# A change to a kernel

A Trainium2 kernel in Tile. Each change is traced through the code before it is run; then its result is given, and at the end why.

## The inputs

From the reference program:

~~~python
D_MODEL = 1024
BATCH = 1
SEQ = 512
DEPTH = 1
GRID_W = 64
CTX_LEN = 256
EPS = 1e-6
N_MOD = 6
SSD_EXPAND = 2
D_SSD = SSD_EXPAND * D_MODEL
SSD_HEADDIM = 64
SSD_HEADS = D_SSD // SSD_HEADDIM
SSD_GROUPS = 4
SSD_HPG = SSD_HEADS // SSD_GROUPS
SSD_STATE = 128
SSD_CONV = 3
SSD_CHUNK = 128
D_BC = SSD_GROUPS * SSD_STATE
D_XBC = D_SSD + 2 * D_BC
DT_MIN = 1e-3
DT_MAX = 1e-1
ATT_HEADS = 16
ATT_KV_HEADS = 4
ATT_GROUP = ATT_HEADS // ATT_KV_HEADS
ATT_HEADDIM = 64
WINDOW = 128
ATT_BLOCK = 128
D_Q = ATT_HEADS * ATT_HEADDIM
D_KV = ATT_KV_HEADS * ATT_HEADDIM
ROPE_BASE = 10000.0
D_FF = 2816
FFN_CONV = 3
N_BRANCH = 2
Z0 = 0
XBC0 = Z0 + D_SSD
DT0 = XBC0 + D_XBC
Q0 = DT0 + 2 * SSD_HEADS
K0 = Q0 + D_Q
V0 = K0 + D_KV
G0 = V0 + D_KV
D_IN = G0 + N_BRANCH * D_MODEL
DEPTH_2 = 4
N_MIXERS = 3
N_SGU_LAYERS = (DEPTH_2 + 2) // 3
N_RWKV_LAYERS = (DEPTH_2 + 1) // 3
N_MLA_LAYERS = DEPTH_2 // 3
RMS_EPS = 1e-6
SGU_WIDTH = 2 * D_MODEL
SGU_CHUNK = 128
SGU_GROUPS = 8
MLA_ROPE = 64
def setup_inputs(seed=0):
    out = dict(first_inputs(seed))
    for name, value in second_inputs(seed + 1).items():
        if name != "x":
            out[name + "_2"] = value
    return out
def setup_inputs(seed=0):
    import zlib
    import numpy as np
    out = dict(_drawn_inputs(seed))
    spreads = {}
    factors = {'ctx': 3.501,
     'b_mod': 4.769,
     'norm1_g': 3.985,
     'norm2_g': 3.273,
     'ssd_conv_b': 8.0,
     'ssd_d': 26.944,
     'ssd_norm_g': 6.044,
     'att_sink': 8.0,
     'ffn_conv_b': 8.0,
     'ctx_2': 4.617,
     'c_ctx_2': 2.815,
     'sgu_gain_2': 8.0,
     'sgu_b_s_2': 8.0,
     'rwkv_w_lora1_2': 4.47,
     'rwkv_w_lora2_2': 4.64,
     'rwkv_a0_2': 8.0,
     'rwkv_k_k_2': 8.0,
     'rwkv_k_a_2': 8.0,
     'rwkv_ln_gain_2': 8.0,
     'rwkv_ln_bias_2': 8.0,
     'mla_q_norm_2': 8.0,
     'mla_kv_norm_2': 8.0,
     'mla_w_uq_2': 3.778,
     'mla_qk_gain_q_2': 8.0,
     'mla_qk_gain_k_2': 8.0}
    for name, (base, spread) in spreads.items():
        noise = np.random.default_rng([zlib.crc32(name.encode()), seed]).standard_normal(out[name].shape)
        drawn = base * np.exp(spread * noise) if base else spread * noise
        out[name] = __import__('jax').numpy.asarray(drawn.astype(out[name].dtype))
    for name, factor in factors.items():
        out[name] = (out[name] * factor).astype(out[name].dtype)
    return out
~~~

## The kernel

This version passes the check below. Parts that the changes do not touch are left out, as marked.

~~~python
from contextlib import ExitStack
from itertools import chain
import numpy as np
import concourse.bass as bass
import concourse.tile as tile
from concourse import mybir
F32 = mybir.dt.float32
F32R = mybir.dt.float32r
BF16 = mybir.dt.bfloat16
AF = mybir.ActivationFunctionType
ALU = mybir.AluOpType
PSUM = bass.MemoryType.PSUM
DRAM = bass.MemoryType.DRAM
AX = mybir.AxisListType
P = 128
D = 1024
L = 512
LC = 256
# ... lines 19 to 25 left out
class Core:
    def __init__(self, ctx, tc, A):
        self.ctx, self.tc, self.nc, self.A = ctx, tc, tc.nc, A
        self.const = ctx.enter_context(tc.tile_pool(name="const", bufs=1))
        self.modp = ctx.enter_context(tc.tile_pool(name="modp", bufs=1))
        self.dram = ctx.enter_context(tc.tile_pool(name="dram", bufs=1, space=DRAM))
        self.sm = ctx.enter_context(tc.tile_pool(name="sm", bufs=2))
# ... lines 33 to 38 left out
        self.ident = self.const.tile([P, P], F32, name="ident")
        nc.sync.dma_start(self.ident, A["c_ident"])
# ... lines 41 to 49 left out
    def open_ps(self, ctx, g=4, m=4, w=0, side="left"):
        mk = lambda n, b: ctx.enter_context(self.tc.tile_pool(name=self.nm(n), bufs=b, space=PSUM, side=side))
        self.pg, self.pm = mk("pg", g), mk("pm", m)
        if w:
            self.pw = mk("pw", w)
    def nm(self, s):
        self.uid += 1
        return f"{s}_{self.uid}"
    def w(self, src, shape):
# ... lines 59 to 71 left out
        if i % 3 in self.pool_w:
            nc.gpsimd.tensor_tensor(lo, raw, hi.bitcast(F32), op=ALU.subtract)
        else:
            nc.vector.tensor_tensor(lo, raw, hi.bitcast(F32), op=ALU.subtract)
# ... lines 76 to 81 left out
    def split(self, hi, lo, src, k=0):
# ... lines 83 to 87 left out
        nc.vector.tensor_tensor(lo, src, hi.bitcast(F32), op=ALU.subtract)
    def mod(self, wsrc, bias, conds, outs, mul=1.0, add=0.0, gain=None):
# ... lines 90 to 101 left out
        for acc, out in zip(accs, outs):
            hi, lo = (self.mp.tile([P, D], F32R, tag="mraw", bufs=2, name=self.nm("mpart")) for _ in range(2))
            nc.scalar.activation(hi, acc, AF.Copy)
            nc.gpsimd.tensor_tensor(lo, acc, hi.bitcast(F32), op=ALU.subtract)
            row = self.dram.tile([1, D], F32, name=self.nm("mrow"))
            for half in range(2):
                sl = slice(half * L, half * L + L)
# ... lines 109 to 114 left out
            nc.vector.tensor_tensor(out, out, bias, op=ALU.add)
# ... lines 116 to 130 left out
    def mod_pe(self, pool, wsrc, bias, conds, outs, add=0.0, gain=None):
        nc = self.nc
        pv = [self.pg.tile([P, L], F32, tag="g", name=self.nm("pmv")) for _ in range(2)]
        for k2 in range(0, KD, 2):
# ... lines 135 to 139 left out
            for k in range(2):
                for w in (hi, lo):
                    for j in range(2):
                        nc.tensor.matmul(pv[j][0:4, :], conds[:, k2 + k, :], w[:, k, j * L:(j + 1) * L],
                                         start=k2 + k == 0 and w is hi, stop=k2 + k == KD - 1 and w is lo)
        row = pool.tile([P, D], F32, tag="mrow", bufs=2, name=self.nm("mrow"))
        pt = self.pg.tile([P, KD, 4], F32, tag="g", name=self.nm("pmt"))
        nc.vector.tensor_copy(row[0:4, 0:L], pv[0][0:4, :])
        nc.scalar.activation(row[0:4, L:D], pv[1][0:4, :], AF.Copy)
        for fb in range(KD):
            nc.tensor.transpose(pt[:, fb, :], row[0:4, fb * P:(fb + 1) * P], self.ident[0:4, 0:4])
        for c, out in enumerate(outs):
            nc.vector.scalar_tensor_tensor(out, pt[:, :, c], add, bias, op0=ALU.add, op1=ALU.add)
            nc.vector.tensor_tensor(out, pt[:, :, 2 + c], out, op=ALU.add)
            if gain is not None:
                nc.vector.tensor_tensor(out, out, gain, op=ALU.mult)
    def ss_add(self, acc, b, first, pool, scale=1.0, eng=None, tag="t1"):
        nc = self.nc
        if first:
            nc.scalar.activation(acc, b, AF.Square, scale=scale)
            return
        sq = pool.tile([P, b.shape[-1]], F32, tag=tag, bufs=2, name=self.nm("sq"))
        nc.scalar.activation(sq, b, AF.Square, scale=scale)
        (eng or nc.vector).tensor_tensor(acc, acc, sq, op=ALU.add)
# ... lines 164 to 169 left out
    def rms_rows(self, blocks, n, width, pool, eng=None):
        acc = pool.tile([P, n], F32, tag=f"t0{n}", bufs=1, name=self.nm("ssa"))
# ... lines 172 to 183 left out
    def rows(self, r, nt):
        nc = self.nc
        out = self.pm.tile([P, nt, P], F32, tag="m", name=self.nm("prs"))
        for j in range(nt):
            self.last_row = nc.tensor.transpose(out[:, j, :], r[:, j:j + 1].to_broadcast([P, P]), self.ident)
        return out.rearrange("p a b -> p (a b)")
    def norm_mod(self, blocks, n, s1, sh, pool, tag, keep=None, dst=None, rs=None):
        nc = self.nc
        if rs is None:
            rs = self.rms_rows(blocks, n, D, pool)
        out = []
        for fb in range(KD):
            t = pool.tile([P, n], F32, tag="t2", bufs=2, name=self.nm("nt"))
            nc.vector.scalar_tensor_tensor(t, blocks[fb], s1[:, fb:fb + 1], rs, op0=ALU.mult, op1=ALU.mult)
            if keep is not None:
                nc.scalar.activation(keep[fb], t, AF.Identity, bias=sh[:, fb:fb + 1])
# ... lines 200 to 205 left out
            nc.scalar.activation(hi, t, AF.Identity, bias=sh[:, fb:fb + 1])
            self.last_lo = nc.vector.scalar_tensor_tensor(lo, t, sh[:, fb:fb + 1], hi.bitcast(F32), op0=ALU.add, op1=ALU.subtract)
            out.append((hi, lo))
        return out
    def gemm(self, ps, w, X, f0, n0=0, n=None, fw=P, k0=0, first=True, last=True):
# ... lines 211 to 221 left out
def sgu_values(K, pool, X, nt, wv, fcs, vs, ssq, outer=(), nv=8):
    nc = K.nc
    for fc in fcs:
# ... lines 225 to 227 left out
        for ts in jobs:
            ps = {t: K.pg.tile([P, 256], F32, tag="g", name=K.nm("pv")) for t in ts}
# ... lines 230 to 234 left out
            for t in ts:
                nc.scalar.activation(vt[:, t, :], ps[t], AF.Gelu_apprx_tanh)
                junk = pool.tile([P, 256], F32, tag="junk", bufs=2, name=K.nm("junk"))
                nc.scalar.activation(junk, vt[:, t, :], AF.Square, accum_out=ssq[:, t, fc:fc + 1])
        vs.append(vt)
def sgu_rest(K, pool, x, n, X, vs, ssq, wuz, wout, gain, ws, bs, gate, done=None):
    nc = K.nc
    nt = n // P
    F = 2 * D
    ss = pool.tile([P, nt], F32, tag="ss", name=K.nm("ss"))
    nc.vector.reduce_sum(ss, ssq, axis=AX.X)
    rs = K.rs_small(ss, nt, F)
    for t in range(nt):
        for fc in range(8):
            nc.vector.tensor_scalar(vs[fc][:, t, :], vs[fc][:, t, :], rs[:, t:t + 1], None, op0=ALU.mult)
    S = []
# ... lines 251 to 289 left out
T = L + LC
CH = 64
NS = T // CH
class Rwkv:
    def __init__(self, K, ctx, W):
        self.K, self.W, self.c_h = K, W, ExitStack()
        nc, tc = K.nc, K.tc
        self.keep = keep = ctx.enter_context(tc.tile_pool(name="rk", bufs=1, side="right"))
        for n in ("mu", "w0", "a0", "k_k", "k_a", "ln_gain", "ln_bias", "r_k", "bones2", "rmask"):
# ... lines 299 to 308 left out
    def shift(self, pool, x, r, s1, sh, lat):
        K, nc = self.K, self.K.nc
        n, c0 = (L, LC + 2) if lat else (LC, 1)
        K.norm_mod(x, n, s1, sh, pool, "h", keep=[h[:, c0:c0 + n] for h in self.h], rs=K.rows(r, n // P))
        for i, (h, xx) in enumerate(zip(self.h, self.xx)):
            s = pool.tile([P, n], F32, tag="s" if lat else "t2", bufs=2, name=K.nm("sh"))
            (nc.vector if i % 2 else nc.gpsimd).tensor_tensor(s, h[:, c0 - 1:c0 - 1 + n], h[:, c0 + 1:c0 + 1 + n], op=ALU.add)
            nc.vector.scalar_tensor_tensor(xx[:, c0 - 1:c0 - 1 + n], s, 0.5, h[:, c0:c0 + n], op0=ALU.mult, op1=ALU.subtract)
    def run(self, ctx, ctx_shift, XD, xc_in, gates):
        K, W = self.K, self.W
# ... lines 319 to 321 left out
        FE = [[[dp.tile([P, NS, P], F32, name=f"fe{hp}_{d}{j}") for j in range(2)] for d in range(2)] for hp in range(8)]
        TD = [dp.tile([64, NS, 4, CH], F32, name=f"td{hp}") for hp in range(8)]
        RD = [dp.tile([P, T], F32, name=f"rd{hp}") for hp in range(8)]
        ZD = [dp.tile([P, T], F32, name=f"zd{hp}") for hp in range(8)]
        VT = [dp.tile([T, D], F32, name=f"vt{d}") for d in range(2)]
        XZ = [dp.tile([P, T + 1], F32, name=f"xz{k}") for k in range(KD)]
        gam = self.keep.tile([P, 16, NS], F32, name="gam")
        bon = self.keep.tile([P, 8, NS, 2], F32, name="bon")
        with ExitStack() as c1:
            xa = c1.enter_context(tc.tile_pool(name="rxa", bufs=1))
            K.open_w(c1, 2, 3)
            with ExitStack() as c2:
                K.open_ps(c2)
                X, lo1 = _rwkv_project(K, c2, xa, self.h, self.xx, ctx_shift, W, RD, XZ, VT)
# ... lines 336 to 338 left out
            K.pw = c_s.enter_context(tc.tile_pool(name="rpw", bufs=1, space=PSUM, side="right"))
            with ExitStack() as c2:
# ... lines 341 to 343 left out
                late = _rwkv_features(K, xa, pool, ri, X, W, lo1, RD, FE, TD, gam, bon, XZ, ZD)
        K.pool_w = (2,)
# ... lines 346 to 349 left out
        with ExitStack() as c2:
            pool0 = c2.enter_context(tc.tile_pool(name="rs0", bufs=1, side="right"))
            ps = c2.enter_context(tc.tile_pool(name="rsp", bufs=1, space=PSUM))
            rest = _rwkv_scan(K, (pool0, pool), ps, W, FE, TD, VT, ZD, O, gam, bon, late)
        c_i.close()
        K.open_w(ctx, 2, 2, side="right")
        keep = c_xc.enter_context(tc.tile_pool(name="xc", bufs=1, side="right"))
# ... lines 357 to 359 left out
        with ExitStack() as c3:
# ... lines 361 to 373 left out
            X = []
# ... lines 375 to 408 left out
CT, LT = slice(0, LC), slice(LC, T)
def _rwkv_proj(K, X, wsrc, l0=LC + 1, last=False):
# ... lines 411 to 414 left out
        K.gemm(pc, w, X, 0, 0, LC, k0=4 * a, first=a == 0, last=a == 1)
        mm = K.gemm(pl, w, X, 0, l0, L, k0=4 * a, first=a == 0, last=a == 1)
    return (pc, pl, mm) if last else (pc, pl)
def _rwkv_project(K, ctx, xa, h, xx, ctx_shift, W, RD, XZ, VT):
# ... lines 419 to 422 left out
    ALL, XC, XL = slice(0, T + 1), slice(0, LC), slice(LC + 1, T + 1)
    def mixed(i, fb, sl=ALL):
        a = pool.tile([P, TP - 2], F32, tag="xm", bufs=2, name=K.nm("xm"))[:, sl]
        hs = slice(sl.start + 1, sl.stop + 1)
# ... lines 427 to 434 left out
    def part(i, fb, X, sl):
# ... lines 436 to 438 left out
        (nc.vector if fb % 2 else nc.gpsimd).tensor_tensor(lo, a, hi.bitcast(F32), op=ALU.subtract)
    def lora(i, fn):
        X = [variant(4 + i, k, pool) for k in range(KD)]
# ... lines 442 to 446 left out
        for d in range(2):
            rows, oth = slice(d * 64, d * 64 + 64), slice(64 - d * 64, 128 - d * 64)
            s = lo1[i][d]
            nc.scalar.activation(s[rows], t[rows], AF.Copy)
            nc.vector.tensor_tensor(s[oth], t[rows], s[rows].bitcast(F32), op=ALU.subtract)
# ... lines 452 to 461 left out
    def r_parts(sl, c0):
        n = sl.stop - sl.start
        ps = [K.pg.tile([P, n], F32, tag="g", name=K.nm("pr")) for _ in range(NFIRST)]
        for a in range(2):
            ws = [K.w(W["w_in"][0, fb, a], [P, 4, P]) for fb in range(NFIRST)]
            for k in range(4):
                x = [t[:, c0:c0 + n] for t in XR[a * 4 + k]]
# ... lines 469 to 491 left out
    for fb in range(8):
# ... lines 493 to 495 left out
        for d in range(2):
# ... lines 497 to 502 left out
            for q in range(2):
                pt = K.pm.tile([P, 3, P], F32, tag="m", name=K.nm("pvt"))
                for t in range(3):
                    nc.tensor.transpose(pt[:, t, :], o[:, (q * 3 + t) * P:(q * 3 + t + 1) * P], K.ident)
                v = pool.tile([P, 3, P], F32, tag="vo", bufs=2, name=K.nm("vo"))
                if q:
                    nc.scalar.activation(v, pt, AF.Copy)
                else:
                    nc.vector.tensor_copy(v, pt)
                nc.sync.dma_start(VT[d][q * 384:(q + 1) * 384, fb * P:(fb + 1) * P].rearrange("(t p) f -> p t f", p=P), v)
    return XK, lo1
def _rwkv_features(K, xa, gpool, ipool, X, W, lo1, RD, FE, TD, gam, bon, XZ, ZD):
# ... lines 515 to 528 left out
    rmask = pool.tile([P, NS, CH], F32, name="rmask")
    nc.gpsimd.memset(rmask, 1.0)
    nc.gpsimd.memset(rmask[:, :, 0:1], 0.0)
    TL = [K.dram.tile([96, 32, 32], F32, name=K.nm("tl")) for _ in range(8)]
    TV = [K.dram.tile([48, 32, 32], F32, name=K.nm("tv")) for _ in range(8)]
    MD = K.dram.tile([8, 2, NS, 2, 2, 32, 32], F32, name=K.nm("md"))
    tt = ipool.tile([64, NS, 4, CH], F32, name="tt")
    nc.gpsimd.memset(tt[32:64, :, :, 0:32], 0.0)
    def keys(hp):
# ... lines 538 to 543 left out
        sq = gpool.tile([P, T], F32, tag="th", bufs=3, name=K.nm("sq"))
        nc.scalar.activation(sq, k, AF.Square, scale=nkk_v[:, hp:hp + 1])
        ps = K.pm.tile([P, 12], F32, tag="m", name=K.nm("pkk"))
        for t in range(6):
            nc.tensor.matmul(ps[:, 2 * t:2 * t + 2], sq[:, t * P:(t + 1) * P], W["bones2"], start=True, stop=True)
        rs = K.rs_small(ps, 12, 1.0, 1e-12)
        nc.gpsimd.tensor_copy(sq.rearrange("p (c o) -> p c o", o=64), rs.rearrange("p (c o) -> p c o", o=1).to_broadcast([P, 12, 64]))
        nkk = pool.tile([P, T], F32, tag="nkk", bufs=2, name=K.nm("nkk"))
        for sl in (slice(0, L), slice(L, T)):
            n = sl.stop - sl.start
            pk = K.pm.tile([P, n], F32, tag="m", name=K.nm("pkt"))
            for t in range(n // P):
                t0 = sl.start + t * P
                nc.tensor.transpose(pk[:, t * P:(t + 1) * P], sq[:, t0:t0 + P], K.ident)
            nc.vector.scalar_tensor_tensor(nkk[:, sl], k[:, sl], nkk_v[:, hp:hp + 1], pk, op0=ALU.mult, op1=ALU.mult)
        return k, r, nkk
    def direction(hp, d, k, r, nkk, l2):
        ds_ = slice(d * CH, (d + 1) * CH)
        def lora(i, bias, tag, bufs):
            src = lo1[i][d]
            o = gpool.tile([P, T], F32, tag=tag, bufs=bufs, name=K.nm("th"))
            for sl in (CT, LT):
# ... lines 566 to 570 left out
                nc.scalar.activation(dst if d == 0 else dst[:, ::-1], p, AF.Tanh, bias=bias, scale=0.5)
# ... lines 572 to 575 left out
        parts = (slice(0, T),) if d == 0 else (CT, LT)
        chunks = lambda t: t.rearrange("p (a b) -> p a b", b=CH)
        e2 = lora(0, w0h[:, d, hp:hp + 1], "th", 3)
        nc.scalar.activation(e2, e2, AF.Identity, bias=ncc, scale=-CC)
        nc.vector.tensor_tensor_scan(e2, rmask.rearrange("p a b -> p (a b)"), e2, 0.0, ALU.mult, ALU.add)
        e1 = pool.tile([P, NS, CH + 1], F32, tag="e1", bufs=2, name=K.nm("e1"))
        nc.gpsimd.memset(e1[:, :, 0:1], 1.0)
        e23 = chunks(e2)
        nc.scalar.activation(e1[:, :, 1:CH + 1], e23, AF.Exp)
        nc.scalar.activation(e2, e2, AF.Exp, scale=-1.0)
        nc.gpsimd.tensor_copy(gam[:, hp * 2 + d, :], e1[:, :, CH])
        a = lora(1, a0h[:, d, hp:hp + 1], "ak", 4)
        a3 = chunks(a)
        ra, bk = (pool.tile([P, NS, P], F32, tag=n, bufs=2, name=K.nm(n)) for n in ("ra", "bk"))
        for sl in parts:
            q = slice(sl.start // CH, sl.stop // CH)
            n3, r3 = chunks(nkk[:, sl]), chunks(r[:, sl])
            if d:
                n3, r3 = n3[:, ::-1, ::-1], r3[:, ::-1, :]
# ... lines 595 to 601 stand in the diff
                for h in range(2):
                    rows = slice(h * 64, h * 64 + 64)
                    mm = nc.tensor.matmul(pM[rows, c, :], bk[rows, q + c, 0:64], ra[rows, q + c, 64:128], start=True, stop=True)
            for c in range(2):
                last = nc.scalar.activation(mt[c][:, q:q + n, :], pM[:, :, 32 * c:32 * c + 32], AF.Copy)
        for h in range(2):
            for b_ in range(2):
                r0 = h * 64 + 32 * b_
                nc.sync.dma_start(MD[hp, b_, :, d, h].rearrange("c s t -> s c t"), mt[b_][r0:r0 + 32])
        nc.scalar.activation(a, a, AF.Identity, bias=ka1[:, hp:hp + 1], scale=ka2[:, hp:hp + 1])
        for sl in parts:
            q = slice(sl.start // CH, sl.stop // CH)
            r3 = chunks(r[:, sl])
            nc.gpsimd.tensor_tensor(a[:, sl], a[:, sl], rv(k, sl), op=ALU.mult)
            if d:
                nc.vector.tensor_tensor(ra[:, q, 0:64], r3[:, ::-1, :], e1[:, q, 1:CH + 1][:, :, ::-1], op=ALU.mult)
            else:
                nc.vector.tensor_tensor(ra[:, q, 0:64], r3, e1[:, q, 1:CH + 1], op=ALU.mult)
        nc.sync.dma_start(FE[hp][d][0], ra)
        nc.gpsimd.tensor_tensor(bk[:, :, 64:128], a3, e23, op=ALU.mult)
        nc.sync.dma_start(FE[hp][d][1], bk)
        return mt[1], a, (mm, last)
    def bonus(hp, r, aks):
        kds = aks[0]
        for sl in (CT, LT):
            nc.gpsimd.tensor_tensor(kds[:, sl], kds[:, sl], aks[1][:, sl][:, ::-1], op=ALU.add)
        nc.vector.scalar_tensor_tensor(kds, kds, W["r_k"][:, hp:hp + 1], r, op0=ALU.mult, op1=ALU.mult)
# ... lines 629 to 635 stand in the diff
            yield from _rwkv_inverse(K, ipool, mts[p], TL[p], TV[p], tt, TD[p])
    mts, done = {}, []
    nxt = keys(0)
    for hp in range(8):
        k, r, nkk = nxt
        l2 = K.w(W["lora2"][hp], [P, 4, P])
        if hp < 7:
            nxt = keys(hp + 1)
        d0 = direction(hp, 0, k, r, nkk, l2)
        with K.tc.issue_after(d0[2][0].ins), K.tc.issue_after(d0[2][1].ins):
            for _ in inverses(hp):
                pass
        d1 = direction(hp, 1, k, r, nkk, l2)
        mts[hp], aks, _ = zip(d0, d1)
# ... lines 650 to 656 stand in the diff
    for k in range(KD):
        a = gpool.tile([P, T], F32, tag="ak", bufs=4, name=K.nm("xz"))
        nc.sync.dma_start(a[:, CT], XZ[k][:, CT])
        nc.sync.dma_start(a[:, LT], XZ[k][:, LC + 1:T + 1])
        hi = xa.tile([P, T + 1], F32R, tag="xvh", bufs=8, name=K.nm("xzh"))
        lo = xa.tile([P, T + 1], F32R, tag="xvl", bufs=8, name=K.nm("xzl"))
        K.split(hi[:, 0:T], lo[:, 0:T], a)
        X.append((hi, lo))
    for hp in range(8):
        pc, pl = _rwkv_proj(K, X, W["w_in"][3, hp], LC)
        o = gpool.tile([P, T], F32, tag="th", bufs=3, name=K.nm("zo"))
        for sl, p in ((CT, pc), (LT, pl)):
# ... lines 669 to 673 left out
def _rwkv_diagonal(K, pool, MD, TL, TV, i):
    nc = K.nc
    lm = pool.tile([P, 32, 32], F32, tag="lm", bufs=2, name=K.nm("lm"))
    nc.sync.dma_start(lm, MD.rearrange("p b c d h s t -> (p b c d h) s t")[i * P:(i + 1) * P])
    lw = pool.tile([P, 32, 32], F32, tag="lw", bufs=2, name=K.nm("lw"))
    nc.gpsimd.memset(lw, 0.0)
    nc.gpsimd.memset(lw.rearrange("l s t -> l (s t)")[:, ::33], 1.0)
    for u in range(31, 0, -1):
        tm = pool.tile([P, 16, 17], F32, tag="tm", bufs=2, name=K.nm("tm"))
        tv = tm.rearrange("l a b -> l (a b)")[:, 0:u * (32 - u)].rearrange("l (a b) -> l a b", a=u)
        nc.vector.tensor_tensor(tv, lm[:, 0:u, u:u + 1].to_broadcast([P, u, 32 - u]),
                                lw[:, u:u + 1, u:32].to_broadcast([P, u, 32 - u]), op=ALU.mult)
        nc.vector.tensor_tensor(lw[:, 0:u, u:32], lw[:, 0:u, u:32], tv, op=ALU.add)
    lt = lm
    nc.scalar.activation(lt.rearrange("l t s -> l s t"), lw, AF.Copy)
    u0 = i * P
    while u0 < (i + 1) * P:
        hp, u = divmod(u0, 96)
        n = min(96 - u, (i + 1) * P - u0)
        l0 = u0 - i * P
        nc.sync.dma_start(TL[hp][u:u + n], lw[l0:l0 + n])
        if u < 48:
            m = min(48 - u, n)
            nc.scalar.dma_start(TV[hp][u:u + m], lt[l0:l0 + m])
        u0 += n
def _rwkv_inverse(K, pool, mts, tl, tv, tt, td):
# ... lines 700 to 703 left out
    v1 = pool.tile([P, NS, 2, 32], F32, tag="v1", bufs=1, name=K.nm("v1"))
# ... lines 705 to 707 left out
    for q in (0, 6):
        for h in range(2):
            rows = slice(h * 64, h * 64 + 32)
            pq = K.pw.tile([P, 6, 2, 32], F32, tag="w", name=K.nm("pq"))
# ... lines 712 to 717 left out
            pw = K.pw.tile([P, 6, 2, 32], F32, tag="w", name=K.nm("pw"))
            for c in range(6):
                for d in range(2):
                    nc.tensor.matmul(pw[0:32, c, d, :], qs[32:64, c, d, :], tt[32:64, q + c, d * 2 + h, 32:64], start=True, stop=True)
            nc.scalar.activation(tt[0:32, q:q + 6, h::2, 32:64], pw[0:32], AF.Copy)
            yield
    nc.sync.dma_start(td, tt)
def _rwkv_scan(K, pools, psum, W, FE, TD, VT, ZD, O, gam, bon, late):
# ... lines 726 to 729 left out
    def prepare(n, hp, seg, out):
        pool = pools[n % 2]
        st = slice(seg * 4, seg * 4 + 4)
# ... lines 733 to 746 left out
        for d in range(2):
            v = VT[d][seg * 256:seg * 256 + 256, hp * P:(hp + 1) * P].rearrange("(i p) f -> p i f", p=CH)
# ... lines 749 to 752 left out
        for d in range(2):
            ks = pools[1].tile([P, 4, P], F32, tag="ks", bufs=2, name=K.nm("ks"))
            pb = psum.tile([P, 4, P], F32, tag="pb", name=K.nm("pb"))
            gc = gam[:, hp * 2 + d, seg * 4:seg * 4 + 4].rearrange("p (c o) -> p c o", o=1)
            nc.gpsimd.tensor_tensor(ks, kb[:, :, d, :], gc.to_broadcast([P, 4, P]), op=ALU.mult)
            for i in range(4):
                nc.tensor.transpose(pb[:, i, :], ks[:, i, :], K.ident)
            nc.scalar.activation(bk[:, :, d, :], pb, AF.Copy)
# ... lines 761 to 771 left out
    def chunk(hp, seg, i, tiles, y):
# ... lines 773 to 776 left out
        pz, py = (c2[0:64, a:a + 4].rearrange("p (d h) v -> p d h v", d=2) for a in (0, 4))
# ... lines 778 to 789 left out
        for d in range(2):
            gc = gam[:, hp * 2 + d, seg * 4 + i:seg * 4 + i + 1]
            for h in range(2):
                rows = slice(h * 64, h * 64 + 64)
# ... lines 794 to 804 left out
    outs, tiles, ys, ahead = [], {}, {}, [iter(()), iter(())]
# ... lines 806 to 809 left out
    for step in range(4 * 12 + 2):
        for q in range(2):
# ... lines 812 to 815 left out
            if i == 0:
                cur = tiles[q] = tiles.pop((hp, seg))
                for h in range(2):
                    rows = slice(h * 64, h * 64 + 64)
# ... lines 820 to 836 left out
            for _ in ahead[q]:
                pass
            y = ys[q]
            if seg == 0:
                jobs = [(y, y, 0)]
            elif seg == 1:
                ysv[hp] = y
                continue
            else:
                jobs = [(ysv[hp], y, LC), (y, ysv[hp], LC + 256)]
            for y0, y1, t0 in jobs:
                outs.append(lambda a=(hp, y0, y1, t0): _rwkv_out(K, pool, W, *a, VT, ZD, O, bon))
    return outs
# ... lines 850 to 882 stand in the diff
    nc.vector.scalar_tensor_tensor(b, pv[:, 0], W["ln_gain"][:, hp:hp + 1], b, op0=ALU.mult, op1=ALU.add)
    nc.gpsimd.tensor_tensor(O[hp][:, t0:t0 + 256], b, z, op=ALU.mult)
NGATES = 12
def mla(K, x, xc, rows, c_xc, mods, W):
    nc, tc = K.nc, K.tc
    (scl, scc), (shl, shc), (gate,) = mods
    dp = K.dram
    ZD = [dp.tile([P, L], F32, name=f"mz{h}") for h in range(16)]
    OD = [dp.tile([P, L], F32, name=f"mo{h}") for h in range(16)]
    with ExitStack() as cx:
        keep = cx.enter_context(tc.tile_pool(name="mk", bufs=1))
        kr = (keep.tile([P, T], F32R, name="krh"), keep.tile([P, T], F32R, name="krl"))
        ssr = keep.tile([P, 6], F32, name="ssr")
        c_in = ExitStack()
        def rope(pool, dst_f, src):
            sw = pool.tile([P, L], F32, tag="sw", bufs=1, name=K.nm("sw"))
# ... lines 899 to 904 left out
        with ExitStack() as c1:
# ... lines 906 to 908 left out
            XC = K.norm_mod(xc, LC, scc, shc, pool, "c", rs=K.rows(rows[0], 2))
# ... lines 910 to 917 left out
            tmp = c_in.enter_context(tc.tile_pool(name="mt", bufs=1, side="right"))
            zp = c_z.enter_context(tc.tile_pool(name="mx", bufs=1, side="right"))
            XL = [tuple(zp.tile([P, L], F32R, name=f"xl{i}{k}") for i in range(2)) for k in range(KD)]
            K.norm_mod(x, L, scl, shl, pool, "l", rs=K.rows(rows[1], 4), dst=XL)
            def normed(blocks, g, dst, n, n0, width):
                rs = K.rms_rows(blocks, n, width, pool)
                for i, b in enumerate(blocks):
                    t = pool.tile([P, n], F32, tag="t2", bufs=2, name=K.nm("cn"))
                    nc.vector.scalar_tensor_tensor(t, b, g[:, i:i + 1], rs, op0=ALU.mult, op1=ALU.mult)
# ... lines 927 to 938 left out
            for X, sl in ((XC, CT), (XL, LT)):
# ... lines 940 to 942 left out
                nc.scalar.activation(sqr[0:64, sl], p, AF.Square)
# ... lines 944 to 981 left out
        if True:
# ... lines 983 to 985 left out
            psum = c2.enter_context(tc.tile_pool(name="mhp", bufs=1, space=PSUM))
# ... lines 987 to 1020 left out
def mla_out(K, pool, src, wdram, a, x, gate):
    nc = K.nc
    X = []
# ... lines 1024 to 1035 left out
def _mla_heads(K, pool, vpool, tmp, W, cqn, kvn, ssr, rope, made):
    nc = K.nc
    SC = 192.0 ** -0.5
    for hp in range(8):
# ... lines 1040 to 1045 left out
        nc.scalar.activation(sqr, p, AF.Square)
# ... lines 1047 to 1050 left out
        for q, n in ((qp, "qp"), (qrf, "qr")):
            S = [pool.tile([P, L], F32R, tag=f"{n}{hh}", bufs=2, name=K.nm(n)) for hh in range(2)]
            for hh in range(2):
                rows, oth = slice(hh * 64, hh * 64 + 64), slice(64 - hh * 64, 128 - hh * 64)
                nc.scalar.activation(S[hh][rows], q[rows], AF.Copy)
                nc.vector.tensor_tensor(S[hh][oth], q[rows], S[hh][rows].bitcast(F32), op=ALU.subtract)
            QR.append(S)
        yield
        for hh in range(2):
            h = hp * 2 + hh
            rows = slice(hh * 64, hh * 64 + 64)
# ... lines 1062 to 1064 left out
            sq = tmp.tile([P, L], F32, tag="sq", bufs=1, name=K.nm("sq"))
            nc.scalar.activation(sq, p, AF.Square)
            nc.gpsimd.tensor_tensor(sq[rows], sq[rows], sqr[rows], op=ALU.add)
            qnx = (pool.tile([P, L], F32R, tag="qnh", bufs=2, name=K.nm("qnh")), pool.tile([P, L], F32R, tag="qnl", bufs=2, name=K.nm("qnl")))
            nc.scalar.activation(qnx[0], p, AF.Copy, scale=W["gqn"])
            nc.vector.scalar_tensor_tensor(qnx[1], p, W["gqn"], qnx[0].bitcast(F32), op0=ALU.mult, op1=ALU.subtract)
            yield
            pq = K.pm.tile([P, 4], F32, tag="m", name=K.nm("pssq"))
            for t in range(4):
                tt = slice(t * P, (t + 1) * P)
                nc.tensor.matmul(pq[:, t:t + 1], sq[:, tt], K.ones[:, 0:1], start=True, stop=True)
# ... lines 1076 to 1085 left out
            for sl in (CT, LT):
# ... lines 1087 to 1089 left out
                nc.scalar.activation(sk[:, sl], p, AF.Square)
                nc.scalar.activation(knx[0][:, sl], p, AF.Copy, scale=W["gkn"])
                nc.vector.scalar_tensor_tensor(knx[1][:, sl], p, W["gkn"], knx[0][:, sl].bitcast(F32), op0=ALU.mult, op1=ALU.subtract)
# ... lines 1093 to 1101 left out
            for t0, nt in ((0, 4), (4, 2)):
                prx = K.pm.tile([P, nt, P], F32, tag="m", name=K.nm("prx"))
                for t in range(nt):
                    nc.tensor.transpose(prx[:, t, :], rk[:, t0 + t:t0 + t + 1].to_broadcast([P, P]), K.ident)
                nc.scalar.activation(rkb[:, t0 * P:(t0 + nt) * P], prx.rearrange("p a b -> p (a b)"), AF.Copy)
            if hh == 0:
                yield
                vx = tuple(vpool[0].tile([P, 6, 256], F32R, tag=n, bufs=2, name=K.nm(n)) for n in ("vh", "vl"))
                for t in range(6):
                    p = K.pg.tile([P, 256], F32, tag="g", name=K.nm("pv"))
# ... lines 1112 to 1115 left out
                    nc.vector.tensor_tensor(vx[1][:, t, :], p, vx[0][:, t, :].bitcast(F32), op=ALU.subtract)
# ... lines 1117 to 1120 left out
def _mla_scores(K, pool, psum, h, operands, kr, Ps):
    nc = K.nc
    qnx, qp, qr, knx, vx, rqs, rqn, rkb = operands
    rows = slice((h % 2) * 64, (h % 2) * 64 + 64)
    for t in range(4):
        tt = slice(t * P, (t + 1) * P)
# ... lines 1127 to 1138 left out
        nc.scalar.activation(sc, sc, AF.Exp, bias=nb, scale=rqs[:, t:t + 1], accum_out=den)
# ... lines 1140 to 1144 left out
def _mla_values(K, pool, psum, h, operands, Ps, ZD, OD):
# ... lines 1146 to 1150 left out
    for kt in range(6):
        pt = psum.tile([P, 4, P], F32, tag="t", bufs=2, name=K.nm("pt"))
        for t in range(4):
            nc.tensor.transpose(pt[:, t, :], Ps[t][:, kt * P:(kt + 1) * P], K.ident)
        px = (pool.tile([P, L], F32R, tag="pth", bufs=2, name=K.nm("pth")), pool.tile([P, L], F32R, tag="ptl", bufs=2, name=K.nm("ptl")))
        ptf = pt.rearrange("p a b -> p (a b)")
        nc.scalar.activation(px[0], ptf, AF.Copy)
        nc.vector.tensor_tensor(px[1], ptf, px[0].bitcast(F32), op=ALU.subtract)
        vsl = slice((h % 2) * P, (h % 2) * P + P)
# ... lines 1160 to 1169 left out
def attention(K, XL, XC, W, GD, AD, steps):
    nc, tc = K.nc, K.tc
    with ExitStack() as cx:
        pool = cx.enter_context(tc.tile_pool(name="at", bufs=1))
        psum = cx.enter_context(tc.tile_pool(name="atp", bufs=1, space=PSUM))
# ... lines 1175 to 1199 left out
        def keys(i, src, sl):
            for hh in range(2):
                rows = slice(hh * 64, hh * 64 + 64)
                for half in range(2):
                    nc.scalar.activation(kh[2 * i + hh][half * 64:half * 64 + 64, sl], src[rows], AF.Copy)
                nc.vector.tensor_tensor(kl[i][rows, sl], src[rows], kh[2 * i + hh][rows, sl].bitcast(F32), op=ALU.subtract)
# ... lines 1206 to 1215 left out
        for t in range(6):
            X, t0 = (XC, t * P) if t < 2 else (XL, (t - 2) * P)
            p = K.pg.tile([P, 256], F32, tag="g", name=K.nm("pv"))
            for k in range(KD):
                xk = (X[k][0][:, t0:t0 + P], X[k][1][:, t0:t0 + P])
# ... lines 1221 to 1223 left out
            nc.vector.tensor_tensor(v[:, t, :, 64:128], p4, v[:, t, :, 0:64].bitcast(F32), op=ALU.subtract)
        def fill():
            def queries(blk):
# ... lines 1227 to 1231 left out
                for hh in range(2):
                    rows, oth = slice(hh * 64, hh * 64 + 64), slice(64 - hh * 64, 128 - hh * 64)
                    s = pool.tile([P, L], F32R, tag=f"q{hh}", bufs=3, name=K.nm("qs"))
                    nc.scalar.activation(s[rows], q[rows], AF.Copy)
                    nc.vector.tensor_tensor(s[oth], q[rows], s[rows].bitcast(F32), op=ALU.subtract)
# ... lines 1237 to 1253 left out
        def scores(blk, hh, Ps, nbs, rds):
            kp, rows = blk // 4, slice(hh * 64, hh * 64 + 64)
# ... lines 1256 to 1258 left out
            for t in range(4):
# ... lines 1260 to 1262 left out
                tt = slice(t * P, (t + 1) * P)
                ws = slice(LC + lo * P, LC + hi * P)
                pw = ps[:, 1, 0:nw]
                nc.tensor.matmul(ps[:, 0, 256:512], q[:, tt], kh[kv][:, CT], start=True, stop=False)
                nc.tensor.matmul(ps[:, 0, 256:512], q[rows, tt], kl[kp][rows, CT], start=False, stop=True)
                nc.tensor.matmul(pw, q[:, tt], kh[kv][:, ws], start=True, stop=False)
                nc.tensor.matmul(pw, q[rows, tt], kl[kp][rows, ws], start=False, stop=False)
# ... lines 1270 to 1275 left out
                nc.vector.reduce_max(mx, s, axis=AX.X)
# ... lines 1277 to 1279 left out
                nc.scalar.activation(pr[:, 0:LC + nw], s, AF.Exp, bias=nb, scale=0.125, accum_out=rds[:, t:t + 1])
                Ps.append(pr)
                yield
        def values(blk, hh, Ps, nbs, rds):
# ... lines 1284 to 1286 left out
            def product(kt, c0, n, ph, pl):
                jobs = [(po[:, c0:c0 + n], v[:, kt, kv, :], ph), (po[0:64, c0:c0 + n], v[:, kt, kv, 0:64], pl)]
# ... lines 1289 to 1291 left out
            nc.scalar.activation(es, nbs, AF.Exp, bias=sink[:, head:head + 1])
# ... lines 1293 to 1295 left out
            for kt in (0, 2, 3, 4, 5, 1):
                ts = range(4) if kt < 2 else range(max(kt - 3, 0), min(kt, 4))
                n = len(ts) * P
                pt = K.pm.tile([P, 4, P], F32, tag="m", name=K.nm("pt"))
                for j, t in enumerate(ts):
                    c = kt if kt < 2 else kt - max(t - 1, 0)
                    nc.tensor.transpose(pt[:, j, :], Ps[t][:, c * P:(c + 1) * P], K.ident)
                ptf = pt.rearrange("p a b -> p (a b)")[:, 0:n]
# ... lines 1304 to 1306 left out
                nc.vector.tensor_tensor(pl, ptf, ph.bitcast(F32), op=ALU.subtract)
# ... lines 1308 to 1313 left out
            for t in range(4):
                nc.tensor.transpose(prd[0:64, t, :], rds[:, t:t + 1].to_broadcast([P, 64]), K.ident)
# ... lines 1316 to 1358 left out
def ssd_steps(K, XL, XC, W, keep, tmp, S):
# ... lines 1360 to 1378 left out
    S.update(cw=cw, cb=cb, ng=ng, db=db, mk=mk, dtT=dtT, dd=dd, laT=laT, ex=ex, wd=wd)
# ... lines 1380 to 1387 left out
    for X, sl in ((XC, CT), (XL, LT)):
# ... lines 1389 to 1392 left out
    pt = K.pm.tile([P, 6, 64], F32, tag="m", name=K.nm("pdtT"))
    for t in range(6):
        nc.tensor.transpose(pt[:, t, :], raw[:, t * P:(t + 1) * P], K.ident[0:64, 0:64])
    x = laT
    nc.vector.tensor_tensor(x, pt, dbias.to_broadcast([P, 6, 64]), op=ALU.add)
# ... lines 1398 to 1434 left out
    nc.vector.tensor_tensor(dd, dtT[:, :, 0:32], dtT[:, :, 32:64], op=ALU.subtract)
def ssd(K, XL, XC, W, V, YD, ssy):
    nc, tc = K.nc, K.tc
    with ExitStack() as cx:
        pool = cx.enter_context(tc.tile_pool(name="ss", bufs=1))
        psum = cx.enter_context(tc.tile_pool(name="ssp", bufs=1, space=PSUM))
        nc.vector.memset(ssy, 0.0)
        cur = {}
        for _ in _ssd_project(K, pool, XL, XC, W, V, 0, cur):
            pass
        for g in range(4):
            nxt, zs = {}, []
            fill = _chain(_ssd_gate(K, pool, XL, W, g, zs), _ssd_project(K, pool, XL, XC, W, V, g + 1, nxt) if g < 3 else ())
            y = pool.tile([P, 4, L], F32, tag="y", bufs=1, name=K.nm("y"))
            for _ in _ssd_scan(K, pool, psum, V, g, cur, y):
# ... lines 1450 to 1452 left out
            _ssd_finish(K, pool, psum, V, g, y, zs, YD, ssy)
# ... lines 1454 to 1457 left out
def _ssd_project(K, pool, XL, XC, W, V, g, out):
    nc = K.nc
    cw, cb = V["cw"], V["cb"]
    def conv(ps, n, fb):
        u = pool.tile([P, L], F32, tag="cu", bufs=2, name=K.nm("cu"))[:, :n]
        nc.scalar.activation(u, ps, AF.Identity, scale=cw[:, 1, fb:fb + 1], bias=cb[:, fb:fb + 1])
# ... lines 1464 to 1475 left out
    for j in range(6):
        fb = (g * 4 + j) if j < 4 else (16 + g if j == 4 else 20 + g)
        w = K.w(W["w_xbc"][fb], [P, KD, P])
        for X, n, nt in ((XC, LC, 2), (XL, L, 4)):
# ... lines 1480 to 1489 left out
            pt = K.pm.tile([P, nt, P], F32, tag="m", name=K.nm("pxT"))
            for i in range(nt):
                nc.tensor.transpose(pt[:, i, :], s[:, i * P:(i + 1) * P], K.ident)
# ... lines 1493 to 1496 left out
            nc.scalar.activation(dst, pt, AF.Copy)
# ... lines 1498 to 1509 left out
def _ssd_scan(K, pool, psum, V, g, A, y):
    nc = K.nc
    dtT, dd, laT, ex, wd, mk = (V[n] for n in ("dtT", "dd", "laT", "ex", "wd", "mk"))
    xT, BT, BF, CF = A["xT"], A["BT"], A["BF"], A["CF"]
    G = slice(g * 8, g * 8 + 8)
    def bc(ap, n=CH):
        return ap.rearrange("p (a o) -> p a o", o=1).to_broadcast([P, ap.shape[1], n])
    def hv(ap):
        return ap.rearrange("p (h v) -> p h v", v=CH)
    def states(t, d, S):
        o = d * 32 + g * 8
        x2 = pool.tile([P, 8, CH], F32, tag="x2", bufs=2, name=K.nm("x2"))
        nc.gpsimd.tensor_tensor(x2, hv(xT(t)), bc(wd[:, t, o:o + 8]), op=ALU.mult)
        p = psum.tile([P, 8, CH], F32, tag="s", name=K.nm("pst"))
        nc.tensor.matmul(p, BT(t), x2, start=True, stop=True)
        S2 = pool.tile([P, 8, CH], F32, tag=f"S{d}", bufs=2, name=K.nm("S"))
        if S is None:
            nc.scalar.activation(S2, p, AF.Copy)
        else:
            nc.gpsimd.tensor_tensor(S2, S, bc(ex[:, t, 128 + o:136 + o]), op=ALU.mult)
            nc.vector.tensor_tensor(S2, S2, p, op=ALU.add)
        return S2
    def off(t, d, S):
# ... lines 1533 to 1536 left out
        nc.vector.tensor_tensor(yo, p, bc(ex[:, t, o:o + 8]), op=ALU.mult)
# ... lines 1538 to 1541 left out
    for c in range(4):
# ... lines 1543 to 1549 left out
        nc.vector.tensor_tensor_reduce(junk, cbs, K.ident, 1.0, 0.0, ALU.mult, ALU.add, accum_out=cbd)
        skip = K.sm.tile([P, 8], F32, tag="skip", name=K.nm("skip"))
        nc.vector.scalar_tensor_tensor(skip, dtT[:, t, G], cbd, V["db"][:, G], op0=ALU.mult, op1=ALU.add)
        pd = psum.tile([P, 8, CH], F32, tag="d", name=K.nm("pyd"))
        for hb in range(2):
# ... lines 1555 to 1566 left out
            for i in range(4):
                nc.scalar.activation(dm[:, i, :], mk[:, 3], AF.Identity, scale=dd[:, t, h0 + i:h0 + i + 1], bias=dtT[:, t, 32 + h0 + i:33 + h0 + i])
# ... lines 1569 to 1578 left out
        nc.gpsimd.tensor_tensor(xd, hv(xT(t)), bc(skip), op=ALU.mult)
# ... lines 1580 to 1583 left out
    for c in range(3, -1, -1):
        t = c + 2
        yo = off(t, 1, Sb)
        yv = hv(y[:, c, :])
        nc.gpsimd.tensor_tensor(yv, yv, yo, op=ALU.add)
# ... lines 1589 to 1591 left out
def _ssd_finish(K, pool, psum, V, g, y, zs, YD, ssy):
    nc = K.nc
    pss = psum.tile([P, 4], F32, tag="q", name=K.nm("pss"))
    for j in range(4):
        z = zs[j]
        pt = K.pm.tile([P, 4, P], F32, tag="m", name=K.nm("pyT"))
        for c in range(4):
            nc.tensor.transpose(pt[:, c, :], y[:, c, j * P:(j + 1) * P], K.ident)
        nc.vector.tensor_tensor(z, pt.rearrange("p a b -> p (a b)"), z, op=ALU.mult)
        sq = pool.tile([P, L], F32, tag="sq", bufs=1, name=K.nm("sq"))
        nc.scalar.activation(sq, z, AF.Square)
        for c in range(4):
            nc.tensor.matmul(pss[:, c:c + 1], sq[:, c * P:(c + 1) * P], K.ones[:, 0:1],
# ... lines 1605 to 1608 left out
def mixer_out(K, x, W, YD, AD, GD, ssy, gate):
    nc, tc = K.nc, K.tc
    with ExitStack() as cx:
        pool = cx.enter_context(tc.tile_pool(name="mx", bufs=1))
        rs = K.sm.tile([P, 4], F32, tag="mrs", name="mrs")
        nc.vector.tensor_scalar(rs, ssy, 0.25, None, op0=ALU.mult)
# ... lines 1615 to 1617 left out
        def load(srcs, tag):
            X = []
# ... lines 1620 to 1651 left out
        K.pump_from = K.n_w + 14
# ... lines 1653 to 1658 left out
def ffn(K, x, r, s1, sh, gate, g, W, side):
    nc, tc = K.nc, K.tc
    with ExitStack() as cx:
# ... lines 1662 to 1668 left out
        X = K.norm_mod(x, L, s1, sh, pool, "f", rs=K.rows(r, 4))
# ... lines 1670 to 1718 left out
    row = np.repeat(np.arange(rows, dtype=np.float32), 64)
# ... lines 1720 to 1799 left out
def network(ctx, tc, A, out):
    nc = tc.nc
    K = Core(ctx, tc, A)
# ... lines 1803 to 1815 left out
    V = {}
    def add(j, key, conds, **kw):
        V[key] = [vp.tile([P, KD], F32, name=f"v_{key}_{n}") for n in range(len(conds))]
        K.modq.append((key, K.mod(A["mw"][j], MB[:, j], conds, V[key], **kw)))
    mod_stack = ExitStack()
    for key in ("sh1", "sc1"):
        V[key] = [vp.tile([P, KD], F32, name=f"v_{key}_{n}") for n in range(2)]
# ... lines 1823 to 1827 left out
        both = [cl2, cc2]
# ... lines 1829 to 1843 left out
    with ExitStack() as c1:
        K.open_w(c1, 2, 3)
        xx = c1.enter_context(tc.tile_pool(name="bx", bufs=1))
        XC = [tuple(xx.tile([P, LC], F32R, name=f"xc{h}{k}") for h in "hl") for k in range(8)]
        XL = [tuple(xx.tile([P, L], F32R, name=f"xl{h}{k}") for h in "hl") for k in range(8)]
# ... lines 1849 to 1865 left out
        K.mp = mod_stack.enter_context(tc.tile_pool(name="mp", bufs=1, side="right"))
# ... lines 1867 to 1869 left out
            return ssd_steps(K, XL, XC, sub("S"), sk, tmp, VS)
# ... lines 1871 to 1882 left out
    K.pump_every = 1
# ... lines 1884 to 1888 left out
    XC = [tuple(cp.tile([P, LC], F32R, name=f"cx{h}{k}") for h in "hl") for k in range(KD)]
    def ctx_norm(pool):
# ... lines 1891 to 1895 left out
        rs = K.rms_rows(xs, LC, D, pool, nc.gpsimd)
# ... lines 1897 to 1900 left out
        K.pool_w = (0, 2)
# ... lines 1902 to 1904 left out
    K.pool_w = (2,)
# ... lines 1906 to 1913 left out
    W = sub("G0")
# ... lines 1915 to 1919 left out
    with ExitStack() as c1:
# ... lines 1921 to 1924 left out
        rs = K.rows(f, 4)
        with tc.issue_after(K.last_row.ins):
            sgu_values(K, cp, XC, 2, W["wv"], range(1, NEARLY), vc, ssc, nv=NEARLY)
        X = K.norm_mod(x, L, sg, V["sh_0"][0], pool, "X", rs=rs)
# ... lines 1929 to 1941 left out
    R = Rwkv(K, ctx, sub("R"))
# ... lines 1943 to 1962 left out
        W = sub("L")
# ... lines 1964 to 1968 left out
        row = mla(K, x, xc, rows, c_xc, [V[f"{n}_2"] for n in ("sc", "sh", "gt")], W)
    W = sub("G1")
    with ExitStack() as c1:
# ... lines 1972 to 1974 left out
        X = K.norm_mod(x, L, V["sc_3"][0], V["sh_3"][0], pool, "X", rs=K.rows(row, 4))
# ... lines 1976 to 1993 left out
~~~

## The check

Each version is built for the chip and then run in the instruction-level simulator with its race detector on. The run must end, and the outputs must be finite and agree with the reference within bounds. A version can fail by a data race, a semaphore race, a deadlock, NaN or inf, wrong values, a read of memory that it has not written, or a refusal by the build. The simulator fills memory that was never written with NaN and refuses most reads of bytes that still belong to an earlier tile. Tile gives a tile its slot at its first write; tiles of one tag take their slots in the order in which the code first writes them, while other ready work may be reordered; a deadlock over slots is found when the kernel is built. The race detector takes semaphore waits and drains, with what follows from them, as order. Queue order serves between TensorE's matmuls and transposes, except in the row-tile case below; on another engine it does not order a compute instruction's write after an earlier compute instruction's read, whatever the distance. It also counts as data races, when nothing orders them, two engines on one PSUM bank and 32-partition quadrant, reads included; two matmuls from different row tiles of one tiling mode into one bank and quadrant; and two Pool instructions in which different Q7 cores both read or both write the same 16 partitions, the cores being counted from each operand's start partition. A wait on an engine's compute instruction covers its earlier compute instructions. Most reads of SBUF or PSUM bytes last written under another tensor's name are refused, padding included.

## Change 1, to the kernel above

~~~diff
--- before.py
+++ after.py
@@ -595,7 +595,7 @@
             nc.vector.scalar_tensor_tensor(bk[:, q, 0:64], a3[:, q], 1.0, n3, op0=ALU.add, op1=ALU.mult)
             nc.vector.tensor_tensor(ra[:, q, 64:128], n3, e1[:, q, 0:CH], op=ALU.mult)
         nc.vector.scalar_tensor_tensor(bk[:, :, 0:64], bk[:, :, 0:64], -0.5, e23, op0=ALU.mult, op1=ALU.mult)
-        mt = [(ipool if c else pool).tile([P, NS, 32], F32, tag=f"mt{c}", bufs=6 if c else 2, name=K.nm("mt")) for c in range(2)]
+        mt = [(ipool if c else pool).tile([P, NS, 32], F32, tag=f"mt{c}", bufs=8 if c else 2, name=K.nm("mt")) for c in range(2)]
         for q, n in ((0, 8), (8, 4)):
             pM = K.pm.tile([P, n, CH], F32, tag="m", name=K.nm("pM"))
             for c in range(n):
@@ -629,7 +629,7 @@
         pb = K.pm.tile([P, NS, 2], F32, tag="m", name=K.nm("pbo"))
         for c in range(NS):
             nc.tensor.matmul(pb[0:64, c, :], kds[:, c * CH:(c + 1) * CH], W["bones2"], start=True, stop=True)
-        nc.vector.tensor_copy(bon[0:64, hp], pb[0:64])
+        nc.vector.tensor_copy(bon[64:128, hp], pb[0:64])
     def inverses(hp):
         while done and done[0][0] <= hp:
             p = done.pop(0)[1]
@@ -650,7 +650,7 @@
         bonus(hp, r, aks)
         g = hp % 4
         if g:
-            _rwkv_diagonal(K, pool, MD, TL, TV, hp // 4 * 3 + g - 1)
+            _rwkv_diagonal(K, gpool, MD, TL, TV, hp // 4 * 3 + g - 1)
             done.extend((hp + LAG, p) for p in ((hp - 1,) if g < 3 else (hp - 1, hp)))
     c_f.close()
     X = []
@@ -850,33 +850,33 @@
 def _rwkv_out(K, pool, W, hp, y0, y1, t0, VT, ZD, O, bon):
     nc = K.nc
     R = slice(0, 64)
-    vo = pool.tile([P, 8, CH], F32, tag="vo", bufs=2, name=K.nm("vo"))
-    nc.sync.dma_start(vo[R].rearrange("p (i h) v -> p i (h v)", h=2), VT[0][t0:t0 + 256, hp * P:(hp + 1) * P].rearrange("(i p) f -> p i f", p=CH))
+    yv = pool.tile([P, 8, CH], F32, tag="y", bufs=2, name=K.nm("y"))
+    y3, vo, V = yv[R], yv[64:128], slice(64, 128)
+    nc.sync.dma_start(vo.rearrange("p (i h) v -> p i (h v)", h=2), VT[0][t0:t0 + 256, hp * P:(hp + 1) * P].rearrange("(i p) f -> p i f", p=CH))
     z = pool.tile([P, 256], F32, tag="oz", bufs=2, name=K.nm("oz"))
     nc.sync.dma_start(z, ZD[hp][:, t0:t0 + 256])
     def bc(ap):
         return ap.rearrange("p (a o) -> p a o", o=1).to_broadcast([64, 8, CH])
-    y = pool.tile([P, 4, 2, CH], F32, tag="y", bufs=2, name=K.nm("y"))
-    nc.vector.tensor_tensor(y[R], y0[R, :, 0], y1[R, ::-1, 1], op=ALU.add)
+    y = y3.rearrange("p (i h) v -> p i h v", h=2)
+    nc.vector.tensor_tensor(y, y0[R, :, 0], y1[R, ::-1, 1], op=ALU.add)
     mn = K.sm.tile([P, 8], F32, tag="mn", name=K.nm("mn"))
-    y3 = y.rearrange("p i h v -> p (i h) v")
-    nc.vector.reduce_sum(mn[R], y3[R], axis=AX.X)
+    nc.vector.reduce_sum(mn[R], y3, axis=AX.X)
     nc.vector.tensor_scalar(mn[R], mn[R], 1.0 / CH, None, op0=ALU.mult)
-    nc.gpsimd.tensor_tensor(y3[R], y3[R], bc(mn[R]), op=ALU.subtract)
+    nc.gpsimd.tensor_tensor(y3, y3, bc(mn[R]), op=ALU.subtract)
     sq = pool.tile([P, 8, CH], F32, tag="ysq", bufs=1, name=K.nm("ysq"))
-    nc.scalar.activation(sq[R], y3[R], AF.Square)
+    nc.scalar.activation(sq[R], y3, AF.Square)
     va = K.sm.tile([P, 8], F32, tag="va", name=K.nm("va"))
     nc.vector.reduce_sum(va[R], sq[R], axis=AX.X)
     nc.vector.tensor_scalar(va[R], va[R], 1.0 / CH, 64e-5, op0=ALU.mult, op1=ALU.add)
     rs = K.sm.tile([P, 8], F32, tag="vr", name=K.nm("vr"))
     nc.gpsimd.tensor_tensor(rs[R], va[R], K.mhalf[R, :8], op=ALU.pow)
-    nc.gpsimd.tensor_tensor(y3[R], y3[R], bc(rs[R]), op=ALU.mult)
+    nc.gpsimd.tensor_tensor(y3, y3, bc(rs[R]), op=ALU.mult)
     c0 = t0 // CH
-    nc.vector.tensor_tensor(vo[R], vo[R], bc(bon[R, hp, c0:c0 + 4].rearrange("p c h -> p (c h)")), op=ALU.mult)
+    nc.vector.tensor_tensor(vo, vo, bc(bon[V, hp, c0:c0 + 4].rearrange("p c h -> p (c h)")), op=ALU.mult)
     pt = K.pw.tile([P, 2, 4, CH], F32, tag="w", name=K.nm("pt"))
     for i in range(4):
-        nc.tensor.transpose(pt[:, 0, i, :], y[R, i].rearrange("p h v -> p (h v)"), K.ident[R, 0:64])
-        nc.tensor.transpose(pt[:, 1, i, :], vo[R, 2 * i:2 * i + 2].rearrange("p h v -> p (h v)"), K.ident[R, 0:64])
+        nc.tensor.transpose(pt[:, 0, i, :], y3[:, 2 * i:2 * i + 2].rearrange("p h v -> p (h v)"), K.ident[R, R])
+        nc.tensor.transpose(pt[:, 1, i, :], vo[:, 2 * i:2 * i + 2].rearrange("p h v -> p (h v)"), K.ident[V, V])
     pv = pt.rearrange("p a i v -> p a (i v)")
     b = pool.tile([P, 256], F32, tag="ob", bufs=2, name=K.nm("ob"))
     nc.scalar.activation(b, pv[:, 1], AF.Identity, bias=W["ln_bias"][:, hp:hp + 1])
~~~

### Trace

1. The diff, hunk by hunk.
- Hunk 1: tag `mt1` in `ipool` goes from `bufs=6` to `bufs=8`; shape `[P, NS, 32]` fp32.
- Hunk 2: the copy out of PSUM tile `pb[0:64]` lands in `bon[64:128, hp]` instead of `bon[0:64, hp]`.
- Hunk 3: `_rwkv_diagonal` takes tags `lm`, `lw`, `tm` from `gpool` instead of `pool`.
- Hunk 4: in `_rwkv_out`, tag `vo` goes away; one tile `yv` `[P, 8, CH]` of tag `y` holds `y3` on partitions 0-63 and `vo` on 64-127; the `bon` read moves to partitions 64-127; the second transpose reads `vo` and `K.ident[V, V]` from partition 64, still into PSUM tile `pt` of tag `w`.

2. Hunk 1. `NS = 768 / 64 = 12`, so one slot is 12 × 32 × 4 = 1536 bytes per partition; two more slots add 3072 bytes. Each `hp` makes two `mt1` tiles, one per direction, so 8 slots hold four values of `hp` instead of three. More slots only loosen slot waits. The pool definitions in lines 336 to 343 are left out, so the SBUF total cannot be formed.

3. Hunk 3. `lm` is 32 × 32 × 4 = 4096 bytes × 2 = 8192, `lw` the same, `tm` 16 × 17 × 4 = 1088 × 2 = 2176, together 18560 bytes before padding. These bytes move from `pool` to `gpool`. Do the tags clash? The printed tags of `gpool` are `th` and `ak`, so they do not. Calls come at `hp` = 1, 2, 3, 5, 6, 7 with `i` = 0, 1, 2, 3, 4, 5. Each call writes `lm` by DMA and `lw` by `memset` before any read, and the stores to `TL` and `TV` release them inside the same call. `gpool` is still used after `c_f.close()` (tags `ak`, `th`), so the 18560 bytes live longer than before; the effect on the peak depends on lines left out.

4. Hunk 2. `nc.vector.tensor_copy(bon[64:128, hp], pb[0:64])` has one PSUM input of 64 partitions × 12 × 2 and an SBUF output of 64 × 12 × 2, starting at partition 64. VectorE may read PSUM and write SBUF. The hang condition in the Trainium skill, "VectorE: DVE Perf Modes", needs two SBUF tensor inputs in different quadrants; this copy has no SBUF input. `bon` is `[P, 8, NS, 2]`, so partitions 64-127 exist. `bonus(hp, r, aks)` runs for `hp` = 0 to 7 and writes all of `bon[64:128]` under the name `bon`.

5. Readers of `bon`. The printed reader is `bon[V, hp, c0:c0 + 4]`. With `t0` = 0, 256, 512, `c0` = 0, 4, 8, reaching chunk 11 of 12, in bounds and written in step 4. `_rwkv_scan` passes `bon` on to `_rwkv_out`; no printed line reads `bon[0:64]` any more. Whether an omitted line does is not shown.

6. `yv` halves. `yv` is 8 × 64 × 4 = 2048 bytes per partition, the size of the old `y`. The DMA writes `vo` = partitions 64-127 from `VT[0][t0:t0 + 256, hp * P:(hp + 1) * P]` as `p i f`, shape 64 × 4 × 128, matching `p i (h v)`. The SBUF side takes its partitions from dim 0. The add `tensor_tensor(y, y0[R, :, 0], y1[R, ::-1, 1])` writes 64 × 4 × 2 × 64, which covers all of `y3`. The DMA and the add touch disjoint partitions, and each half is written under the name of `yv` before it is read.

7. Engine operands on the halves. `reduce_sum(mn[R], y3)`, the Square into `sq[R]`, and the two Pool instructions on `y3` all start at partition 0 for every operand, so Q7 cores 0 to 3 keep partitions 0-63. `tensor_tensor(vo, vo, bc(bon[V, ...]))` has both SBUF inputs starting at partition 64, the same quadrant, and `bc` broadcasts to `[64, 8, CH]` from 4 × 2 = 8 values. Shapes and start partitions agree.

8. Values of the transposes. `y3[:, 2 * i:2 * i + 2]` flattened is 64 × 128 and equals the old `y[R, i]`, since the middle index is `2 * i + h`. `K.ident[V, V]` is the lower right 64 × 64 block of the identity, itself an identity, starting on partition 64 like `vo`. Both SBUF operands share a start partition, so the tile position is well defined: row 64. The outputs are 128 partitions × 64 columns. Arithmetically the result is unchanged.

9. PSUM placement. `pt = K.pw.tile([P, 2, 4, CH], F32, tag="w")` is 2 × 4 × 64 × 4 = 2048 bytes per partition, exactly one bank. `pt[:, 0, i, :]` covers bytes 256·i to 256·i + 255, and `pt[:, 1, i, :]` bytes 1024 + 256·i onward.
- i = 0: transpose A reads rows 0-63 and writes bytes 0-255; B reads rows 64-127 and writes bytes 1024-1279.
- i = 1: A bytes 256-511, B bytes 1280-1535.
- i = 3: A bytes 768-1023, B bytes 1792-2047.
All eight write partitions 0-127, all four quadrants of the same bank.

10. Are A and B from different row tiles of one tiling mode? The Trainium skill, "TensorE: Matmul & The Clock Gate", states that a transpose is a matmul with transpose mode on, and that the row of the tile position comes from the partition where the SBUF operands start. A has 64 rows from partition 0, B has 64 rows from partition 64; both have 128 output partitions, so the tile size is the same and only the row position differs. Before the change both read `R`, one row tile, and queue order sufficed.

11. Does anything order A against B? They wait on their producers: A on the Pool multiply of `y3`, B on the VectorE multiply of `vo`. Neither wait follows from the other transpose's completion. Tile gives these two TensorE instructions queue order only, and the check does not accept queue order across row tiles of one tiling mode that write one bank and quadrant. No drain, other engine's access or second PSUM tile lies between them; the Activation read of `pv[:, 1]` comes after the loop. The Trainium skill, "PSUM — Partial Sum Buffer", states that different row tiles cannot access one bank together, and that such writes raise the collision error.

12. Is the printed `pM` loop a counterexample? There `pM[rows, c, :]` for `h` = 0 and 1 goes to partitions 0-63 and 64-127, different quadrants of the bank. In `pt` both row tiles write the same quadrants, which is the case the check counts as a race.

13. Weighing. Steps 4 to 8 close on printed lines. A space refusal from steps 2 and 3 would come first but is only possible: 3072 bytes added, 18560 moved, 4096 saved by dropping tag `vo`, totals not shown. The conflict of steps 9 to 11 holds on every schedule and is met at the first call of `_rwkv_out`, trip i = 0. The forecast is a data race on the PSUM bank of `pt`.

Verdict before the run: it fails with a data race (chance of passing: 6 in 100).

### Result

The version failed with a data race.

~~~text
PsumBankConflict: PSUM bank conflict (core 0): PE WRITE(pt_4794_24884) and the earlier PE WRITE(pt_4794_24884) both use PSUM bank 7, partitions 0-31, and nothing orders them: the earlier instruction is PE instruction #13232 and engine PE is only synchronized with PE instructions through #13220. PSUM collision: two Tensor Engine matmuls from different row tiles (stationary operands at SBUF partitions 0 and 64, tiling mode 64x128) write the same PSUM bank quadrant (partitions 0-127 and 0-127) without ordering. The PE array runs different row tiles of one tiling mode concurrently; on trn2 this is NRT error 1004 (PSUM_COLLISION) at 4 or more fp32 columns per matmul and silently wrong sums at 1-2 columns.
Prior Instruction I-24885 :  PE Matmult wait:S[Pool_49]>=732 out=[dt.float32@pt_4794_24884_set:[[512, 128], [1, 64]]] in=[dt.float32@ident_66_set:[[128, 64], [1, 64]], dt.float32@y_4788_24866_set:[[512, 64], [1, 128]]] start_tensor_calc=True stop_tensor_calc=True is_transpose=True tile_size=(64, 128) tile_position=(0, 0) 
Current Instruction I-24886 :  PE Matmult wait:S[DMAHW4_49]>=2016 out=[dt.float32@pt_4794_24884_set+256:[[512, 128], [1, 64]]] in=[dt.float32@ident_66_set+8256:[[128, 64], [1, 64]], dt.float32@y_4788_24866_set+32768:[[512, 64], [1, 128]]] start_tensor_calc=True stop_tensor_calc=True is_transpose=True tile_size=(64, 128) tile_position=(64, 0) 
~~~

## Trying a fix

Steps 9 to 11 found it: PE #13232 writes `pt` in bank 7 from SBUF partition 64, I-24885 from partition 0, unordered beyond #13220. The repair must remove the second row tile; one 128-row transpose of `yv` does so without another bank.

~~~diff
--- before.py
+++ after.py
@@ -874,12 +874,11 @@
     c0 = t0 // CH
     nc.vector.tensor_tensor(vo, vo, bc(bon[V, hp, c0:c0 + 4].rearrange("p c h -> p (c h)")), op=ALU.mult)
-    pt = K.pw.tile([P, 2, 4, CH], F32, tag="w", name=K.nm("pt"))
+    pt = K.pw.tile([P, 4, 2, CH], F32, tag="w", name=K.nm("pt"))
     for i in range(4):
-        nc.tensor.transpose(pt[:, 0, i, :], y3[:, 2 * i:2 * i + 2].rearrange("p h v -> p (h v)"), K.ident[R, R])
-        nc.tensor.transpose(pt[:, 1, i, :], vo[:, 2 * i:2 * i + 2].rearrange("p h v -> p (h v)"), K.ident[V, V])
-    pv = pt.rearrange("p a i v -> p a (i v)")
+        nc.tensor.transpose(pt[:, i].rearrange("p a v -> p (a v)"), yv[:, 2 * i:2 * i + 2].rearrange("p h v -> p (h v)"), K.ident)
     b = pool.tile([P, 256], F32, tag="ob", bufs=2, name=K.nm("ob"))
-    nc.scalar.activation(b, pv[:, 1], AF.Identity, bias=W["ln_bias"][:, hp:hp + 1])
-    nc.vector.scalar_tensor_tensor(b, pv[:, 0], W["ln_gain"][:, hp:hp + 1], b, op0=ALU.mult, op1=ALU.add)
+    b3 = b.rearrange("p (i v) -> p i v", v=CH)
+    nc.scalar.activation(b3, pt[:, :, 1], AF.Identity, bias=W["ln_bias"][:, hp:hp + 1])
+    nc.vector.scalar_tensor_tensor(b3, pt[:, :, 0], W["ln_gain"][:, hp:hp + 1], b3, op0=ALU.mult, op1=ALU.add)
     nc.gpsimd.tensor_tensor(O[hp][:, t0:t0 + 256], b, z, op=ALU.mult)
 NGATES = 12
~~~

Each transpose now reads all 128 partitions of `yv`, so the four writes of `pt` share one row position and queue order serves. Columns 0-63 of each 128-column block hold `y3`, columns 64-127 `vo`; the strided reads restore the order in `b3`. `pt` stays at 2048 bytes, one bank, and no tile is added. The remaining risks are a shape refusal of a view and a later fault of change 1 that this race hid. Chance of passing: 88 in 100.

The patched version passed the check.

The run confirms that the patch cures the fault; the patched version was not run on a chip. Each transpose now waits for both halves of `yv`. The `bufs=8`, `gpool` and `bon` hunks passed only together with it. The cause's "PE #13232 writes `pt` in bank 7 from SBUF partition 64" is false: #13232 is the earlier write, I-24885, from partition 0, and I-24886 is the one from partition 64. "The repair must remove the second row tile" is too strict: a PSUM tile in another bank for each row tile, or a semaphore wait between the writes, would also meet the rule; neither was run. The printed code shows no other place to mend.

## Why change 1 failed

The rule that decides the case stands in the check: different row tiles of one tiling mode must not write one bank and quadrant without an order between them. Before the change both transposes read `R` with `K.ident[R, 0:64]`, one row tile, so queue order protected them.

A chip would be harmed too: the message gives error 1004 on trn2 at 4 or more fp32 columns per matmul, and these write 64. The chip case is not run.

The trace in hindsight. Steps 9 to 11 decided it.

Step 11 does not name the wait that the message shows on the second transpose: "They wait on their producers: A on the Pool multiply of `y3`, B on the VectorE multiply of `vo`". I-24886 carries `wait:S[DMAHW4_49]>=2016`; a wait on the multiply is not shown there and may be covered by an earlier one. Neither orders it after I-24885.

Steps 2, 3 and 5 left questions open that rest on left-out lines; step 12 rests on the printed `pM[rows, c, :]` and is right. Step 13's "Steps 4 to 8 close on printed lines" is too strong, because step 5 leaves open whether an omitted line reads `bon[0:64]`. The build succeeded, so space suffices. The patched version keeps those hunks and passed, so no omitted line reads unwritten `bon[0:64]` in simulation.

To carry over. When a change moves a matmul or transpose operand to another start partition (here from 0 to 64), check whether its PSUM output shares a bank and quadrant with a write from another row tile of the same tile size. TensorE queue order does not separate such writes; a semaphore wait on the earlier one does.
